# A change to a kernel

A Trainium2 kernel in raw Bass. Each change is traced through the code before it is run; then its result is given, and at the end why.

## The inputs

From the reference program:

~~~python
D_MODEL = 2048
BATCH = 1
SEQ = 256
DEPTH = 2
DEC_BATCH = 8
DEC_SEQ = 4
PAST_LEN = 1024
PAGE_SIZE = 128
N_EVEN = (DEPTH + 1) // 2
N_ODD = DEPTH // 2
W_A = D_MODEL // 2
H_A = 8
DH_A = W_A // H_A
MOBA_BLOCK = 256
MOBA_TOPK = 3
Q_CHUNK = 16
W_B = D_MODEL // 2
POOL_WINDOWS = (2, 4, 8, 16)
N_POOL = len(POOL_WINDOWS)
GW_B = W_B // N_POOL
POOL_HIST = max(POOL_WINDOWS) - 1
W_C = D_MODEL
H_C = 8
DH_C = W_C // H_C
MLSTM_CHUNK = 64
F_BIAS = 3.0
EPS = 1e-6
kernel_name = 'moba_pool_mlstm_hybrid_step'
_drawn_inputs = setup_inputs
def setup_inputs(seed: int = 0) -> dict:
    key = jax.random.key(seed)
    ks = jax.random.split(key, 24)
    f32 = jnp.float32
    n_pages = PAST_LEN // PAGE_SIZE
    n_used = DEC_BATCH * n_pages
    n_phys = n_used + max(1, n_used // 4)
    page_table = jax.random.permutation(ks[0], n_phys)[:n_used].reshape(DEC_BATCH, n_pages).astype(jnp.int32)
    nrm = lambda k, shp, s=1.0: jax.random.normal(k, shp, f32) * s
    return {
        'x_prompt': nrm(ks[1], (BATCH, SEQ, D_MODEL)),
        'x_sample': nrm(ks[2], (DEC_BATCH, DEC_SEQ, D_MODEL)),
        'cache_k': nrm(ks[3], (N_EVEN, n_phys, PAGE_SIZE, H_A, DH_A)),
        'cache_v': nrm(ks[4], (N_EVEN, n_phys, PAGE_SIZE, H_A, DH_A)),
        'state_pool': nrm(ks[5], (N_EVEN, DEC_BATCH, POOL_HIST, W_B)),
        'state_C': nrm(ks[6], (N_ODD, DEC_BATCH, H_C, DH_C, DH_C), DH_C ** -0.5),
        'state_n': nrm(ks[7], (N_ODD, DEC_BATCH, H_C, DH_C), 0.5),
        'state_m': nrm(ks[8], (N_ODD, DEC_BATCH, H_C), 0.5),
        'page_table': page_table,
        'c_prompt': nrm(ks[9], (BATCH, D_MODEL)),
        'c_sample': nrm(ks[10], (DEC_BATCH, D_MODEL)),
        'ada_w': nrm(ks[11], (DEPTH, D_MODEL, 3 * D_MODEL), 0.5 * D_MODEL ** -0.5),
        'ada_b': nrm(ks[12], (DEPTH, 3 * D_MODEL), 0.01),
        'norm_pre': 1.0 + nrm(ks[13], (DEPTH, D_MODEL), 0.05),
        'norm_post': 1.0 + nrm(ks[14], (DEPTH, D_MODEL), 0.05),
        'w_in_even': nrm(ks[15], (N_EVEN, D_MODEL, 4 * W_A + 2 * W_B), D_MODEL ** -0.5),
        'pool_w': nrm(ks[16], (N_EVEN, N_POOL, GW_B, GW_B), GW_B ** -0.5),
        'pool_scale': 1.0 + nrm(ks[17], (N_EVEN, W_B), 0.1),
        'w_out_even': nrm(ks[18], (N_EVEN, W_A + W_B, D_MODEL), (W_A + W_B) ** -0.5),
        'w_in_odd': nrm(ks[19], (N_ODD, D_MODEL, 5 * W_C + 2 * H_C), D_MODEL ** -0.5),
        'b_igate': nrm(ks[20], (N_ODD, H_C), 0.1),
        'b_fgate': F_BIAS + nrm(ks[21], (N_ODD, H_C), 0.5),
        'head_norm': 1.0 + nrm(ks[22], (N_ODD, W_C), 0.05),
        'w_out_odd': nrm(ks[23], (N_ODD, W_C, D_MODEL), W_C ** -0.5),
    }
def setup_inputs(seed=0):
    import zlib
    import numpy as np
    out = dict(_drawn_inputs(seed))
    spreads = {}
    factors = {}
    for name, (base, spread) in spreads.items():
        noise = np.random.default_rng([zlib.crc32(name.encode()), seed]).standard_normal(out[name].shape)
        drawn = base * np.exp(spread * noise) if base else spread * noise
        out[name] = __import__('jax').numpy.asarray(drawn.astype(out[name].dtype))
    for name, factor in factors.items():
        out[name] = (out[name] * factor).astype(out[name].dtype)
    return out
~~~

## The kernel

This version passes the check below. Parts that the changes do not touch are left out, as marked.

~~~python
import math
from contextlib import ExitStack, contextmanager
import concourse.bass as bass
from concourse import mybir
F32 = mybir.dt.float32
F32R = mybir.dt.float32r
I32 = mybir.dt.int32
ALU = mybir.AluOpType
ACT = mybir.ActivationFunctionType
AX = mybir.AxisListType
P = 128
D = 2048
KC = D // P
TP, SB, ST = 256, 8, 4
TS = SB * ST
NT = TP + TS
NC = 1 + SB
H = 8
DH = 128
WA = H * DH
PAGES, PAGE = 8, 128
PAST = PAGES * PAGE
# ... lines 23 to 25 left out
HIST = 15
GW = 256
DC = 256
EPS = 1e-6
# ... lines 30 to 38 stand in the diff
CONST = {}
_at = 0
for _n, _w in (("ident", P), ("dist", 384), ("slope", H), ("cneg", 384), ("sbias", PAST), ("own", SB * TS), ("sneg", TS),
# ... lines 42 to 45 left out
def slab_plan():
    first, slot, uses, before = {}, [], [], []
    last, count = {}, {}
    for name, kind in PHASES:
        first[name] = len(slot)
        for s in SLOTS_FOR[kind] * TRIPS[kind]:
# ... lines 52 to 70 left out
def trunk_kernel(nc, A, OUT):
    first, slot, uses, before = slab_plan()
    ctx = ExitStack()
    with ctx:
        def sb(name, shape, dt=F32):
            return ctx.enter_context(nc.sbuf_tensor(name, shape, dt))
        def sem(name):
            return ctx.enter_context(nc.semaphore(name))
        wbuf = sb("wbuf", [P, 2, KC, GW])
# ... lines 80 to 83 left out
        xT = sb("xT", [P, KC, NT])
        yT = sb("yT", [P, KC, NT])
# ... lines 86 to 89 left out
        scT = sb("scT", [P, KC, NC])
        rstd = sb("rstd", [P, NT])
# ... lines 92 to 107 left out
            def take(self, rows, *dims):
                n = math.prod(dims)
                ap = arena[0:rows, self.at:self.at + n]
                self.at += n
                assert self.at <= arena_words, self.at
                if len(dims) == 2:
                    return ap.rearrange("p (a b) -> p a b", b=dims[1])
                if len(dims) == 3:
                    return ap.rearrange("p (a b c) -> p a b c", b=dims[1], c=dims[2])
                return ap
        bank = [ctx.enter_context(nc.psum_tensor(f"bank{i}", [P, 512], F32)) for i in range(4)]
        pair = [ctx.enter_context(nc.psum_tensor(f"pair{i}", [P, 1024], F32)) for i in range(2)]
        bank += [pair[0][:, 0:512], pair[0][:, 512:1024], pair[1][:, 0:512], pair[1][:, 512:1024]]
        proj = bank[0:2]
        w_loaded = [[sem(f"w_loaded{s}{half}") for half in "ab"] for s in range(2)]
        hi_ready = sem("hi_ready")
        lo_ready = sem("lo_ready")
# ... lines 125 to 127 left out
        proj_free = sem("proj_free")
        act_order, dve_order = sem("act_order"), sem("dve_order")
        phase_met = sem("phase_met")
        small_loaded = sem("small_loaded")
        ptab_loaded = sem("ptab_loaded")
        stored = sem("stored")
        block = ctx.enter_context(nc.Block())
        pe, act, dve, pool, sp = nc.tensor, nc.scalar, nc.vector, nc.gpsimd, nc.sync
        class Own:
# ... lines 137 to 156 left out
            def turns(self, start, end, **per):
                with self.eng.Fori(start, end) as i:
                    self.turn = ((i - start) if start else i, per)
                    for name, c in self.counts.items():
                        c.enter(*self.turn_of(name))
                    yield i
                    did = {n: c.k for n, c in self.counts.items() if c.k}
                    assert did == per, f"a turn raises {did}"
                    for c in self.counts.values():
                        c.leave(end - start)
                    self.turn = None
        AO, VO = Own(act, act_order), Own(dve, dve_order)
        def apart(eng):
            eng.wait_ge(small_loaded, 16 * N_SMALL)
        n_store = [0]
        def store(out, in_, slow=False):
            n_store[0] += 1
            act.dma_start(out, in_, allow_slow_non_contiguous=slow).then_inc(stored, 16)
        S = {}
# ... lines 176 to 182 stand in the diff
        signals("ga_exp", "gb_exp", "scores", "x_max", "p_exp", "p_ready", "pt_turned",
                "pt_read", "ktok_turned", "ktok_read", "vtok_turned", "vtok_read", "att_out", "att_read")
        signals("hist_turned", "hist_read", "u_turned", "u_read", "d_ready", "pool_out", "pool_read", "pool_loaded")
        signals("qk_kept", "silu_gb", "gate_done", "cp_stored", "kt_turned", "kt_read_act", "kt_read_dve", "s_scores", "s_read", "s_max", "s_exp", "s_ready", "s_turned", "s_pt", "s_out", "s_out_read", "qm_ready", "v_used", "s_rows", "s_rows_read")
        k_loaded = [sem(f"k_loaded{s}") for s in range(KD)]
        v_loaded = [sem(f"v_loaded{s}") for s in range(VD)]
        signals("gate_sums", "g_ln", "gl_ready", "rows_ready", "cw_turned", "cw_read", "wg_loaded", "sn_loaded",
                "m0_loaded", "gx")
        signals("rm", "nm_bc", "kt_t", "kt_r", "vt_t", "vt_r", "st", "e_in", "e_exp", "w_ready", "bc2", "bc2_r",
# ... lines 192 to 194 left out
        c_stored = [sem(f"c_stored{s}") for s in range(8)]
        signals("y_turned", "y_read")
        def wview(w):
            return w.rearrange("(kc p) n -> p kc n", p=P)
        w_ada = [wview(A["ada_w"][l, :, :]) for l in range(2)]
        w_even = wview(A["w_in_even"][0, :, :])
        w_out = [wview(A["w_out_even"][0, :, :]), wview(A["w_out_odd"][0, :, :])]
        w_odd = wview(A["w_in_odd"][0, :, :])
        kpage = A["cache_k"][0].rearrange("g t h d -> t g (h d)")
        vpage = A["cache_v"][0].rearrange("g t h d -> t g (h d)")
        stateC = A["state_C"][0].rearrange("b h (v p) d -> p b h v d", p=P)
        outC = OUT["C_sample"][0].rearrange("b h (v p) d -> p b h v d", p=P)
        EVEN_COL = [j * WA for j in range(6)]
        ODD_COL = [0, D, 2 * D, 3 * D, 4 * D]
# ... lines 209 to 219 stand in the diff
        early_at = ar.at
        ar.at = mod_at
        sq = ar.take(P, KC, NT)
        ar = Arena()
# ... lines 224 to 226 left out
        vtok_s = ar.take(TS, WA)
        sample_at = ar.at
        gbs = ar.take(P, 8, NT)
        even_common = ar.at
        ktok_s = ar.take(TS, WA)
# ... lines 232 to 242 left out
        ar.at = even_common
        hist = ar.take(120, WA)
# ... lines 245 to 247 left out
        dT = ar.take(P, 2, NT)
        pw = ar.take(P, 8, GW)
# ... lines 250 to 256 stand in the diff
        XW = PAST + TS
        sx = [ar.take(TS, XW)]
        pT = ar.take(P, 9 * TS)
        so = ar.take(TS, WA)
        sstat = ar.take(TS, 16)
        ar = Arena()
        cring = ar.take(P, 8, 2 * DC)
# ... lines 264 to 294 left out
        ar.at = early_at
# ... lines 296 to 298 left out
        ar.at = mod_at
        gr.update({n: ar.take(H, NT) for n in ("ig", "lf", "t1", "b", "c", "M")})
        ar.at = e_at
# ... lines 302 to 305 left out
        split_before, split_first, n_split = [], {}, 0
# ... lines 307 to 315 left out
        def load_slab(n, src, turns=0):
            for half in range(2):
                b = before[n]
                if b is not None and kind_of[b] == "ada":
                    sp.wait_ge(proj_ready, turns * 4 + (2 * b + half + 1))
                elif b is not None:
                    sp.wait_ge(lo_ready, turns * (4 * len(SLOTS_FOR[kind_of[b]])) + (4 * split_before[b] + 2 * (half + 1)))
                sp.dma_start(wbuf[:, slot[n], 8 * half:8 * half + 8, :], src[:, 8 * half:8 * half + 8, :]).then_inc(w_loaded[slot[n]][half], 16)
        def load_first(name, source):
            for j in range(len(SLOTS_FOR[KINDS[name]])):
                load_slab(first[name] + j, source(0, j))
# ... lines 327 to 336 left out
        def load_odd():
            base, per = first["odd"], 5
            for j in range(per):
                load_slab(base + j, cols(w_odd, ODD_COL[j]))
                if j == 2:
                    sp.wait_ge(phase_met, 12)
                    for b in range(SB):
                        sp.dma_start(cring[:, b, :].rearrange("p (v d) -> p v d", v=2), stateC[:, b, 0, :, :]).then_inc(c_loaded[b], 16)
            with sp.Fori(1, H) as h:
                for j in range(per):
                    load_slab(base + per + j, cols(w_odd, h * GW + ODD_COL[j]), h - 1)
                    if j == 3:
                        for b in range(SB):
                            sp.wait_ge(c_stored[b], h * 16)
                            sp.dma_start(cring[:, b, :].rearrange("p (v d) -> p v d", v=2),
                                         stateC[:, b, bass.ds(h, 1), :, :].rearrange("p h v d -> p (h v) d")).then_inc(c_loaded[b], 16)
        @block.sync
        def _(eng):
# ... lines 355 to 362 stand in the diff
                    if not (first_turn and j < depth):
                        sp.wait_ge(freed, b * (PAGES * per_page) + (j + 1 - depth) * per_page)
                    page = sp.value_load(ptab[0:1, bass.ds(b * PAGES + j, 1)], min_val=0, max_val=79)
                    sp.dma_start(ring[:, j % depth, :], cache[:, bass.ds(page, 1), :].rearrange("t g x -> t (g x)"))\
# ... lines 367 to 377 stand in the diff
            load_phase("out1", lambda i, j: cols(w_out[1], i * (2 * GW) + j * GW))
        @block.gpsimd
        def _(eng):
            with pool.Fori(0, H) as h:
                for b in range(SB):
                    pool.wait_ge(S["c_new"], h * SB + (b + 1))
                    pool.dma_start(outC[:, b, bass.ds(h, 1), :, :].rearrange("p h v d -> p (h v) d"),
                                   cring[:, b, :].rearrange("p (v d) -> p v d", v=2)).then_inc(c_stored[b], 16)
            for b in range(SB):
                pool.wait_ge(c_stored[b], 16 * H)
        def slab_count(n0, i, per_phase, j):
            return i * per_phase + (n0 + j)
        def turn(out, in_, rows, width):
            return pe.transpose(out, in_, ident[0:rows, 0:rows])
        @block.tensor
        def _(eng):
            def product(phase, i, j):
                per, n = len(SLOTS_FOR[KINDS[phase]]), first[phase] + j
                for q in range(4):
                    pe.wait_ge(h_lo_ready, 4 * in_phase[phase] + q + 1)
                    pe.wait_ge(lo_ready, quarter(phase, i, j, q))
                    for mt in range(2):
                        if q == 0:
                            pe.wait_ge(proj_free, i * (2 * per) + (2 * n + mt + PF - 1))
# ... lines 402 to 411 left out
            def product_c(phase, i, j):
                n = first[phase] + j
                s = slot[n]
                for kc in range(KC):
                    if kc % 8 == 0:
                        pe.wait_ge(w_loaded[s][kc // 8], i * 16 + 16 * uses[n])
                    if kc == 0:
                        pe.wait_ge(proj_free, i * 4 + (2 * n + PF - 2))
                    last = pe.matmul(proj[j][0:NC, 0:GW], scT[:, kc, :], wbuf[:, s, kc, :], start=kc == 0, stop=kc == KC - 1)
                    if kc % 8 == 7:
                        last.then_inc(proj_ready, 1)
            def turn_mod(l):
                pe.wait_ge(proj_free, 2 * (first[f"ada{l}"] + 2 * TRIPS["ada"]) + PF)
                for c in range(48):
                    last = turn(bank[2][:, c * NC:(c + 1) * NC], mod_rows[l][:, c * P:(c + 1) * P], NC, P)
                last.then_inc(S["mod_turned"], 1)
            def wait_read(phase, i, j):
                pe.wait_ge(proj_free, i * (2 * len(SLOTS_FOR[KINDS[phase]])) + (2 * (first[phase] + j) + 2 + PF))
            def sum_squares(key, t):
                for q in range(4):
                    pe.wait_ge(S["x_squared"], 4 * norm[key] + q + 1)
                    for c in range(4 * q, 4 * q + 4):
                        last = pe.matmul(bank[4][:, 0:NT], ones[:, :], t[:, c, :], start=c == 0, stop=c == KC - 1)
                last.then_inc(S["x_summed"], 1)
            def meet(own_last, value):
                pe.wait_ge(own_last, value)
                pe.sem_inc(phase_met, 1)
# ... lines 439 to 444 stand in the diff
                b = bank[6 + c % 2]
# ... lines 446 to 459 stand in the diff
            meet(S["mod_turned"], 1)
            pe.wait_ge(phase_met, 3)
            with pe.Fori(0, TRIPS["even"]) as g:
                product("even", g, 0)
                product("even", g, 1)
                product("even", g, 2)
                wait_read("even", g, 1)
# ... lines 467 to 481 left out
                for hh in range(2):
                    pe.wait_ge(S["p_ready"], g * 2 + (hh + 1))
                    for k in range(3):
                        last = turn(bank[6 + hh][:, k * P:(k + 1) * P], xs[hh][:, k * P:(k + 1) * P], P, P)
                    last.then_inc(S["pt_turned"], 1)
                product("even", g, 5)
# ... lines 488 to 492 left out
                    last = pe.matmul(bank[2][:, hh * TP + P:(hh + 1) * TP], v[:, 1, :], pts[hh][:, TP:384], start=False, stop=True,
                                     skip_group_check=True)
# ... lines 495 to 509 stand in the diff
                    pe.wait_ge(S["hist_read"], 2)
                if g == 1:
# ... lines 512 to 520 left out
            pe.wait_ge(phase_met, 9)
            def turn_page(b, j):
                pe.wait_ge(k_loaded[j % KD], b * (16 * PAGES // KD) + 16 * (j // KD + 1))
                pe.wait_ge(S["kt_read_act"], b * PAGES + (j + 1))
                pe.wait_ge(S["kt_read_dve"], b * PAGES + (j + 1))
                for hh in range(2):
                    for h in range(4):
                        last = turn(bank[hh][:, h * P:(h + 1) * P], kring[:, j % KD, (4 * hh + h) * P:(4 * hh + h + 1) * P], P, P)
                    last.then_inc(S["kt_turned"], 1)
            def sample_scores(b):
# ... lines 531 to 533 left out
                for j in range(PAGES):
                    pe.wait_ge(S["kt_read_act"], b * PAGES + (j + 2))
                    pe.wait_ge(S["kt_read_dve"], b * PAGES + (j + 2))
# ... lines 537 to 544 left out
            def sample_values(b):
# ... lines 546 to 550 left out
                turn(bank[3][0:TS, PAGES * TS:(PAGES + 1) * TS], sx[0][:, PAST:XW], TS, TS).then_inc(S["s_turned"], 1)
                pe.wait_ge(S["s_pt"], b + 1)
                for j in range(PAGES):
                    pe.wait_ge(v_loaded[j % VD], b * (16 * PAGES // VD) + 16 * (j // VD + 1))
# ... lines 555 to 573 left out
            pe.wait_ge(phase_met, 12)
# ... lines 575 to 577 left out
            sum_squares("post0", sq)
            pe.wait_ge(proj_free, 2 * first["ada1"] + PF)
            with pe.Fori(0, TRIPS["ada"] // 2) as i:
                for j in range(2):
                    product_c("ada1", i, j)
            sum_squares("pre1", yT)
            with pe.Fori(TRIPS["ada"] // 2, TRIPS["ada"]) as i:
                for j in range(2):
                    product_c("ada1", i, j)
            turn_mod(1)
            pe.wait_ge(S["wg_loaded"], 16)
            pe.wait_ge(S["sn_loaded"], 16)
# ... lines 590 to 598 stand in the diff
            for k, r in enumerate((gr["c"], gr["w"])):
                for s in range(3):
                    n = P if s < 2 else TS
                    last = turn(bank[5][0:n, 24 * k + 8 * s:24 * k + 8 * s + 8], r[:, s * P:s * P + n], H, n)
            last.then_inc(S["cw_turned"], 1)
            pe.wait_ge(S["cw_read"], 1)
            with pe.Fori(0, H) as h:
                product("odd", h, 0)
# ... lines 607 to 612 left out
                wait_read("odd", h, 1)
# ... lines 614 to 626 left out
                wait_read("odd", h, 2)
# ... lines 628 to 712 left out
            for dc in range(2):
                turn(bank[4][0:64, dc * P:(dc + 1) * P], nnew[:, dc, :], P, 64)
                last = turn(bank[2][0:H, dc * P:(dc + 1) * P], nprm[:, dc, :], P, H)
            last.then_inc(S["n_turned"], 1)
            with pe.Fori(0, TRIPS["out"]) as i:
# ... lines 718 to 727 stand in the diff
                    last = turn(bank[5 + k % 2][0:rows_, c * P:(c + 1) * P], xT[:, 4 * f + c, tc * P:tc * P + rows_], P, rows_)
                last.then_inc(S["y_turned"], 1)
        @block.scalar
        def _(eng):
            A1 = AO.link
            def high(phase, i, j, quarters):
                n = first[phase] + j
                s = slot[n]
                for q in quarters:
                    act.wait_ge(w_loaded[s][q // 2], i * (16 * SLOTS_FOR[KINDS[phase]].count(s)) + 16 * uses[n])
                    act.wait_ge(unit_used, quarter(phase, i, j, q))
                    A1(act.activation(w_hi[:, q, :, :], wbuf[:, s, 4 * q:4 * q + 4, :], ACT.Copy), hi_ready)
# ... lines 740 to 749 left out
            def high_h(phase, ready=None):
                for q in range(4):
                    if ready:
                        ready(q)
                    A1(act.activation(h_hi[:, 4 * q:4 * q + 4, :], yT[:, 4 * q:4 * q + 4, :], ACT.Copy), h_hi_ready)
            def squares(key, src, dst):
                for q in range(4):
                    A1(act.activation(dst[:, 4 * q:4 * q + 4, :], src[:, 4 * q:4 * q + 4, :], ACT.Square), S["x_squared"])
            def root(key, summed, n):
                act.wait_ge(S["x_summed"], norm[key] + 1)
                A1(act.activation(rstd[:, :], summed, ACT.Ln, bias=eps, scale=1.0 / n))
                A1(act.activation(rstd[:, :], rstd[:, :], ACT.Exp, scale=-0.5), S["x_rstd"])
# ... lines 762 to 769 stand in the diff
            act.dma_start(prow[64:72, 1, :], A["pool_scale"].rearrange("l (c p) -> (l c) p", p=P)).then_inc(small_loaded, 16)
# ... lines 771 to 798 stand in the diff
            kout = OUT["k_prompt"][0, 0].rearrange("(c p) h d -> p c (h d)", p=P)
            vout = OUT["v_prompt"][0, 0].rearrange("(c p) h d -> p c (h d)", p=P)
            with AO.turns(0, TRIPS["even"], hi_ready=24, proj_free=12, ktok_read=1, vtok_read=1, ga_exp=1, gb_exp=1, p_exp=2, pt_read=2, act_order=8) as g:
                act.wait_ge(S["qk_kept"], g + 1)
                evacuate("even", g, 0, into(zq))
                evacuate("even", g, 1, into(zk))
                evacuate("even", g, 2, into(zv))
                def tokens(tok, tok_s, turned, read, out):
                    act.wait_ge(S[turned], g + 1)
                    act.wait_ge(stored, g * 32 + (16 if tok is ktok else 32))
                    A1(act.activation(tok[:, :, :].rearrange("p a n -> p (a n)"), bank[4][:, :], ACT.Copy))
                    A1(act.activation(tok_s[:, bass.ds(g * GW, GW)], bank[5][0:TS, 0:GW], ACT.Copy), S[read])
                    act.dma_start(out[:, :, bass.ds(g * GW, GW)], tok[:, :, :]).then_inc(stored, 16)
# ... lines 812 to 837 left out
            even_stored = 16 * 2 * TRIPS["even"] + 16
            act.wait_ge(stored, even_stored)
            for name, tok in (("k_sample", ktok_s), ("v_sample", vtok_s)):
                store(OUT[name][0].rearrange("b t h d -> (b t) (h d)"), tok[:, :])
            act.wait_ge(stored, even_stored + 32)
            act.sem_inc(phase_met, 1)
            act.wait_ge(phase_met, 6)
            act.dma_start(hist[:, :], A["state_pool"][0].rearrange("b j c -> (b j) c")).then_inc(S["pool_loaded"], 16)
            act.dma_start(pw[:, :, :], A["pool_w"][0].rearrange("g (c p) d -> p (g c) d", p=P)).then_inc(S["pool_loaded"], 16)
            store(OUT["pool_sample"][0][:, 0:HIST - ST, :], A["state_pool"][0][:, ST:HIST, :])
            act.wait_ge(S["u_turned"], 1)
# ... lines 849 to 853 left out
            act.wait_ge(stored, even_stored + 32 + 16 * (2 + SB))
            act.sem_inc(phase_met, 1)
            act.wait_ge(phase_met, 9)
            def halves(b):
                for j in range(PAGES):
                    act.wait_ge(S["kt_turned"], b * (2 * PAGES) + (2 * j + 1))
# ... lines 860 to 873 left out
            act.sem_inc(phase_met, 1)
            act.wait_ge(phase_met, 12)
            act.dma_start(wg[:, :, :], w_odd[:, :, 5 * D:5 * D + 2 * H]).then_inc(S["wg_loaded"], 16)
            act.dma_start(snin[:, :], A["state_n"][0].rearrange("b h d -> (b h) d")).then_inc(S["sn_loaded"], 16)
            act.dma_start(gr["w"][:, 0:SB], A["state_m"][0].rearrange("b h -> h b"), allow_slow_non_contiguous=True).then_inc(S["m0_loaded"], 16)
            def read_mix(phase):
                def outs(i, j):
                    return lambda mt, b: A1(act.activation(yT[:, bass.ds(i * 4 + (2 * j + mt), 1), :].rearrange("p a t -> p (a t)"), b[:, 0:NT], ACT.Copy), proj_free)
                with AO.turns(0, TRIPS["out"] - 1, proj_free=4, hi_ready=8) as i:
                    for j in range(2):
                        evacuate(phase, i, j, outs(i, j))
                i = TRIPS["out"] - 1
                for j in range(2):
                    evacuate(phase, i, j, outs(i, j), more=j == 0)
            high_h("out0")
            read_mix("out0")
            squares("post0", yT, sq)
            root("post0", bank[4][:, 0:NT], D)
# ... lines 892 to 906 stand in the diff
            act.wait_ge(S["gl_ready"], 1)
            A1(act.activation(rows[:, NT:3 * NT], rows[:, NT:3 * NT], ACT.Exp))
            A1(act.activation(gr["w"][:, :], gr["w"][:, :], ACT.Exp), S["rows_ready"])
            store(OUT["m_prompt"][0].rearrange("a h -> h a"), gr["t1"][:, TP - 1:TP])
            store(OUT["m_sample"][0].rearrange("b h -> h b"), gr["t1"][:, TP:NT].rearrange("h (b t) -> h b t", t=ST)[:, :, ST - 1], slow=True)
            act.wait_ge(stored, even_stored + 16 * n_store[0])
            n_store.append(even_stored + 16 * n_store[0])
            cp_stored = S["cp_stored"]
            with AO.turns(0, H, hi_ready=20, hs_squared=1, proj_free=10, kt_r=1, vt_r=1, e_exp=1, bc2_r=1, smp_r=1, ct_r=SB, ns_read=1, cp_read=1, act_order=4) as h:
                for j, z in enumerate((oz["q"], oz["k"])):
                    evacuate("odd", h, j, lambda mt, b: A1(act.activation(z[:, mt, :], b[:, 0:NT], ACT.Copy, scale=KSCALE if j else 1.0), proj_free))
# ... lines 918 to 949 left out
                A1(act.activation(hsq[:, :, :], yT[:, bass.ds(h * 2, 2), :], ACT.Square), S["hs_squared"])
# ... lines 951 to 953 left out
            high_h("out1", lambda q: act.wait_ge(S["hs_done"], 2 * q + 2))
# ... lines 955 to 957 left out
            store(OUT["n_sample"][0].rearrange("b h d -> (b h) d"), nout[:, :, :].rearrange("p a n -> p (a n)"))
            store(OUT["n_prompt"][0, 0], npout[:, :, :].rearrange("p a n -> p (a n)"))
# ... lines 960 to 975 stand in the diff
        def _(eng):
            V1 = VO.link
            def wide(ap, n):
                return ap.unsqueeze(2).broadcast_to([ap.shape[0], ap.shape[1], n])
            def over(ap, n):
                return ap.unsqueeze(1).broadcast_to([ap.shape[0], n, ap.shape[1]])
# ... lines 982 to 988 stand in the diff
                    dve.wait_ge(hi_ready, quarter(phase, i, j, q))
                    V1(dve.tensor_tensor(w_lo[:, q, :, :], wbuf[:, s, 4 * q:4 * q + 4, :], w_hi[:, q, :, :].bitcast(F32), ALU.subtract), lo_ready)
            def low_h(phase, q):
                dve.wait_ge(h_hi_ready, 4 * in_phase[phase] + q + 1)
                c = slice(4 * q, 4 * q + 4)
                V1(dve.tensor_tensor(h_lo[:, c, :], yT[:, c, :], h_hi[:, c, :].bitcast(F32), ALU.subtract), h_lo_ready)
            def low_mix_rest(phase):
                with VO.turns(0, TRIPS["out"] - 1, lo_ready=8) as i:
                    low(phase, i, 1)
                    low(phase, i + 1, 0)
                low(phase, TRIPS["out"] - 1, 1)
            def prepare(l):
                dve.wait_ge(S["mod_turned"], l + 1)
                m = modT[:, 48 * l:48 * (l + 1), :]
                V1(dve.tensor_tensor(m, bank[2][:, 0:48 * NC].rearrange("p (c n) -> p c n", n=NC), wide(adab[:, 48 * l:48 * (l + 1)], NC), ALU.add))
# ... lines 1004 to 1027 stand in the diff
            V1(dve.memset(ones[:, :], 1.0), S["ones_set"])
            dve.wait_ge(S["prm_turned"], 1)
            V1(dve.tensor_copy(prm[:, :], bank[5][:, 0:184]))
            dve.wait_ge(S["c_exp"], 1)
# ... lines 1032 to 1047 stand in the diff
                low("even", g, 2)
                dve.wait_ge(proj_free, g * 12 + (2 * first["even"] + 4 + PF))
                V1(dve.tensor_copy(qTs[:, bass.ds(g * 2, 2), :], zq[:, :, TP:NT]))
                V1(dve.tensor_copy(kTs[:, bass.ds(g * 2, 2), :], zk[:, :, TP:NT]), S["qk_kept"])
                low("even", g, 3)
                for hh in range(2):
                    dve.wait_ge(S["scores"], g * 2 + (hh + 1))
                    V1(dve.scalar_tensor_tensor(out=xs[hh][:, :], in0=const("dist"), scalar=const("slope")[:, bass.ds(g * 2 + hh, 1)],
                                                in1=bank[2 + hh][:, 0:384], op0=ALU.mult, op1=ALU.add))
# ... lines 1057 to 1079 left out
            dve.sem_inc(phase_met, 1)
            dve.wait_ge(phase_met, 6)
# ... lines 1082 to 1093 left out
            for g, w in enumerate(WINDOWS):
# ... lines 1095 to 1115 left out
                if g == 0:
                    dve.wait_ge(S["u_turned"], 1)
# ... lines 1118 to 1120 left out
            dve.sem_inc(phase_met, 1)
            dve.wait_ge(phase_met, 9)
# ... lines 1123 to 1127 left out
            def scores_of(b, first_turn):
# ... lines 1129 to 1131 left out
                for j in range(PAGES):
                    dve.wait_ge(S["kt_turned"], b * (2 * PAGES) + (2 * j + 2))
# ... lines 1134 to 1166 left out
            dve.sem_inc(phase_met, 1)
            dve.wait_ge(phase_met, 12)
            dve.wait_ge(S["m0_loaded"], 16)
            V1(dve.memset(m0[:, 0:TP], 0.0))
            V1(dve.tensor_copy(m0[:, TP:NT].rearrange("h (b t) -> h b t", t=ST), wide(gr["w"][:, 0:SB], ST)))
            for q in range(4):
# ... lines 1173 to 1182 stand in the diff
            V1(dve.scalar_tensor_tensor(out=gr["M"][:, :], in0=gr["t1"][:, :], scalar=-1.0, in1=gr["t1"][:, :], op0=ALU.mult, op1=ALU.max), S["gx"])
            dve.wait_ge(S["g_ln"], 1)
            V1(dve.scalar_tensor_tensor(out=gr["lf"][:, :], in0=gr["t1"][:, :], scalar=0.0, in1=gr["w"][:, :], op0=ALU.min, op1=ALU.subtract))
            V1(dve.tensor_tensor_scan(gr["b"][:, :], const("keep", H), gr["lf"][:, :], 0.0, ALU.mult, ALU.add))
            V1(dve.tensor_tensor(gr["c"][:, :], gr["ig"][:, :], gr["b"][:, :], ALU.subtract))
            V1(dve.tensor_tensor_scan(gr["M"][:, :], const("cut", H), gr["c"][:, :], 0.0, ALU.add, ALU.max))
            V1(dve.tensor_tensor(gr["M"][:, :], gr["M"][:, :], m0[:, :], ALU.max))
            V1(dve.tensor_tensor(gr["t1"][:, :], gr["b"][:, :], gr["M"][:, :], ALU.add))
# ... lines 1191 to 1203 left out
            dve.wait_ge(stored, n_store[1])
# ... lines 1205 to 1214 left out
            with VO.turns(0, H, lo_ready=20, hs_read=1, rm=1, wc_ready=1, e_in=1, kw_ready=1, w_ready=1, qi_ready=1, km_ready=SB, ws_ready=1, c_new=SB,
# ... lines 1216 to 1265 left out
                dve.wait_ge(proj_free, h * 10 + (2 * first["odd"] + 8 + PF))
# ... lines 1267 to 1273 left out
                dve.wait_ge(proj_free, h * 10 + (2 * first["odd"] + 10 + PF))
# ... lines 1275 to 1345 left out
~~~

## The check

Each version is built for the chip and then run in the instruction-level simulator with its race detector on. The run must end, and the outputs must be finite and agree with the reference within bounds. A version can fail by a data race, a semaphore race, a deadlock, NaN or inf, wrong values, a read of memory that it has not written, or a refusal by the build. The simulator fills memory that was never written with NaN and refuses most reads of bytes that still belong to an earlier tile.

## Change 1, to the kernel above

~~~diff
--- before.py
+++ after.py
@@ -30,9 +30,9 @@
 BIG = 1e30
 SCALE = DH ** -0.5
 KSCALE = DC ** -0.5
-KD, VD = 4, 2
+KD, VD = 4, 4
 PF = 4
-N_SMALL = 12
+N_SMALL = 10
 SLOTS_FOR = dict(ada=(0, 1), even=(0, 1, 0, 1, 0, 1), out=(0, 1), odd=(0, 1, 0, 1, 0))
 TRIPS = dict(ada=12, even=4, out=4, odd=8)
 PHASES = (("ada0", "ada"), ("even", "even"), ("out0", "out"), ("ada1", "ada"), ("odd", "odd"), ("out1", "out"))
@@ -176,7 +176,7 @@
         def signals(*names):
             for n in names:
                 S[n] = sem(n)
-        signals("c_exp", "c_silu", "c_turned", "c_read", "prm_turned", "x_turned", "x_read", "ones_set")
+        signals("x_loaded", "c_exp", "c_silu", "c_turned", "c_read", "prm_turned", "x_turned", "x_read", "ones_set")
         signals("x_squared", "x_summed", "x_rstd", "norm_done")
         norm = dict(pre0=0, post0=1, pre1=2, post1=3)
         signals("mod_turned")
@@ -209,11 +209,12 @@
         ar = Arena()
         xin = ar.take(P, 2, D)
         xsin = ar.take(TS, D)
+        rows_at = ar.at
+        mod_rows = [ar.take(NC, 3 * D)]
+        prow = ar.take(P, 2, P)
+        ar.at = rows_at
         cin = ar.take(NC, D)
         cexp = ar.take(NC, D)
-        prow = ar.take(P, 2, P)
-        ar.at = 0
-        mod_rows = [ar.take(NC, 3 * D)]
         mod_at = 4096 + 576
         ar.at = mod_at
         mod_rows.append(ar.take(NC, 3 * D))
@@ -250,7 +251,7 @@
         utok = ar.take(HIST, WA)
         ustok = ar.take(TS, WA)
         ar.at = sample_at
-        kring = ar.take(P, KD, WA)
+        kring = wbuf[:, 1, :, :].rearrange("p k n -> p (k n)").rearrange("p (a b) -> p a b", a=KD)
         vring = ar.take(P, VD, WA)
         ktp = [ar.take(P, 2, 512) for _ in range(2)]
         qm = [ar.take(P, H * (TS + ST))]
@@ -355,8 +356,8 @@
             load_phase("ada0", lambda i, j: cols(w_ada[0], i * (2 * GW) + j * GW))
             load_phase("even", lambda i, j: cols(w_even, i * GW + EVEN_COL[j]))
             out0_source = lambda i, j: cols(w_out[0], i * (2 * GW) + j * GW)
-            load_first("out0", out0_source)
-            sp.wait_ge(phase_met, 9)
+            load_slab(first["out0"], out0_source(0, 0))
+            sp.wait_ge(lo_ready, 4 * split_before[first["out0"]])
             sp.wait_ge(ptab_loaded, 16)
             def load_pages(b, ring, depth, cache, loaded, freed, per_page, first_turn):
                 for j in range(PAGES):
@@ -367,11 +368,14 @@
                       .then_inc(loaded[j % depth], 16)
             load_pages(0, kring, KD, kpage, k_loaded, S["kt_turned"], 2, True)
             load_pages(1, kring, KD, kpage, k_loaded, S["kt_turned"], 2, False)
+            sp.wait_ge(phase_met, 9)
             load_pages(0, vring, VD, vpage, v_loaded, S["v_used"], 1, True)
             with sp.Fori(2, SB) as b:
                 load_pages(b, kring, KD, kpage, k_loaded, S["kt_turned"], 2, False)
                 load_pages(b - 1, vring, VD, vpage, v_loaded, S["v_used"], 1, False)
             load_pages(SB - 1, vring, VD, vpage, v_loaded, S["v_used"], 1, False)
+            sp.wait_ge(S["kt_turned"], 2 * PAGES * SB)
+            load_slab(first["out0"] + 1, out0_source(0, 1))
             load_rest("out0", out0_source)
             load_phase("ada1", lambda i, j: cols(w_ada[1], i * (2 * GW) + j * GW))
             load_odd()
@@ -439,6 +443,15 @@
             pe.wait_ge(small_loaded, 16 * N_SMALL)
             turn(bank[5][:, 0:96], prow[0:96, 0, :], 96, P)
             turn(bank[5][:, 96:184], prow[0:88, 1, :], 88, P).then_inc(S["prm_turned"], 1)
+            pe.wait_ge(S["c_silu"], 1)
+            for c in range(KC):
+                last = turn(bank[2][:, c * NC:(c + 1) * NC], cin[:, c * P:(c + 1) * P], NC, P)
+            last.then_inc(S["c_turned"], 1)
+            pe.wait_ge(S["c_read"], 1)
+            with pe.Fori(0, TRIPS["ada"] // 2) as i:
+                for j in range(2):
+                    product_c("ada0", i, j)
+            pe.wait_ge(S["x_loaded"], 32)
             for c in range(KC):
                 if c >= 2:
                     pe.wait_ge(S["x_read"], c - 1)
@@ -446,14 +459,12 @@
                 turn(b[:, 0:P], xin[:, 0, c * P:(c + 1) * P], P, P)
                 turn(b[:, P:2 * P], xin[:, 1, c * P:(c + 1) * P], P, P)
                 turn(b[:, TP:NT], xsin[:, c * P:(c + 1) * P], TS, P).then_inc(S["x_turned"], 1)
-            pe.wait_ge(S["c_silu"], 1)
-            for c in range(KC):
-                last = turn(bank[2][:, c * NC:(c + 1) * NC], cin[:, c * P:(c + 1) * P], NC, P)
-            last.then_inc(S["c_turned"], 1)
             pe.wait_ge(S["ones_set"], 1)
+            with pe.Fori(TRIPS["ada"] // 2, TRIPS["ada"] - 2) as i:
+                for j in range(2):
+                    product_c("ada0", i, j)
             sum_squares("pre0", yT)
-            pe.wait_ge(S["c_read"], 1)
-            with pe.Fori(0, TRIPS["ada"]) as i:
+            with pe.Fori(TRIPS["ada"] - 2, TRIPS["ada"]) as i:
                 for j in range(2):
                     product_c("ada0", i, j)
             turn_mod(0)
@@ -495,15 +506,15 @@
                 last.then_inc(S["att_out"], 1)
             meet(S["att_out"], TRIPS["even"])
             pe.wait_ge(phase_met, 6)
+            for c in range(8):
+                turn(pair[0][0:HIST, c * P:(c + 1) * P], yT[:, 8 + c, TP - HIST:TP], P, HIST)
+                last = turn(pair[1][0:TS, c * P:(c + 1) * P], yT[:, 8 + c, TP:NT], P, TS)
+            last.then_inc(S["u_turned"], 1)
             pe.wait_ge(S["pool_loaded"], 32)
             for c in range(8):
                 b = bank[2 + c // 4]
                 last = turn(b[:, (c % 4) * 120:(c % 4 + 1) * 120], hist[:, c * P:(c + 1) * P], 120, P)
             last.then_inc(S["hist_turned"], 1)
-            for c in range(8):
-                turn(pair[0][0:HIST, c * P:(c + 1) * P], yT[:, 8 + c, TP - HIST:TP], P, HIST)
-                last = turn(pair[1][0:TS, c * P:(c + 1) * P], yT[:, 8 + c, TP:NT], P, TS)
-            last.then_inc(S["u_turned"], 1)
             for g in range(4):
                 pe.wait_ge(S["d_ready"], g + 1)
                 if g == 0:
@@ -590,9 +601,10 @@
             for dc in range(2):
                 last = turn(bank[4][:, dc * 64:(dc + 1) * 64], snin[:, dc * P:(dc + 1) * P], 64, P)
             last
-            pe.wait_ge(S["norm_done"], norm["pre1"] + 1)
-            for k in range(2):
-                for kc in range(KC):
+            for kc in range(KC):
+                if kc % 4 == 0:
+                    pe.wait_ge(S["norm_done"], 4 * norm["pre1"] + kc // 4 + 1)
+                for k in range(2):
                     last = pe.matmul(bank[2 + k][0:H, 0:NT], wg[:, kc, k * H:(k + 1) * H], yT[:, kc, :], start=kc == 0, stop=kc == KC - 1)
             last.then_inc(S["gate_sums"], 1)
             pe.wait_ge(S["rows_ready"], 1)
@@ -718,10 +730,10 @@
                 for j in range(2):
                     product("out1", i, j)
             sum_squares("post1", sq)
-            pe.wait_ge(S["norm_done"], norm["post1"] + 1)
             for k in range(12):
-                tc, f = k // 4, k % 4
+                f, tc = k // 3, k % 3
                 rows_ = P if tc < 2 else TS
+                pe.wait_ge(S["norm_done"], 4 * norm["post1"] + f + 1)
                 if k >= 2:
                     pe.wait_ge(S["y_read"], k - 1)
                 for c in range(4):
@@ -762,8 +774,6 @@
             act.dma_start(cin[0:1, :], A["c_prompt"]).then_inc(small_loaded, 16)
             act.dma_start(cin[1:NC, :], A["c_sample"]).then_inc(small_loaded, 16)
             act.dma_start(cst[:, :], A["constants"]).then_inc(small_loaded, 16)
-            act.dma_start(xin[:, :, :], A["x_prompt"][0].rearrange("(c p) d -> p c d", p=P)).then_inc(small_loaded, 16)
-            act.dma_start(xsin[:, :], A["x_sample"].rearrange("b t d -> (b t) d")).then_inc(small_loaded, 16)
             act.dma_start(prow[0:96, 0, :], A["ada_b"].rearrange("l (c p) -> (l c) p", p=P)).then_inc(small_loaded, 16)
             act.dma_start(prow[0:32, 1, :], A["norm_pre"].rearrange("l (c p) -> (l c) p", p=P)).then_inc(small_loaded, 16)
             act.dma_start(prow[32:64, 1, :], A["norm_post"].rearrange("l (c p) -> (l c) p", p=P)).then_inc(small_loaded, 16)
@@ -771,28 +781,36 @@
             act.dma_start(prow[72:88, 1, :], A["head_norm"].rearrange("l (c p) -> (l c) p", p=P)).then_inc(small_loaded, 16)
             act.dma_start(bif[:, 0:1], A["b_igate"].rearrange("a h -> h a")).then_inc(small_loaded, 16)
             act.dma_start(bif[:, 1:2], A["b_fgate"].rearrange("a h -> h a")).then_inc(small_loaded, 16)
+            act.dma_start(xin[:, :, :], A["x_prompt"][0].rearrange("(c p) d -> p c d", p=P)).then_inc(S["x_loaded"], 16)
+            act.dma_start(xsin[:, :], A["x_sample"].rearrange("b t d -> (b t) d")).then_inc(S["x_loaded"], 16)
             act.dma_start(ptab[:, :], A["page_table"].rearrange("b (g a) -> a (b g)", a=1)).then_inc(ptab_loaded, 16)
             for s, n in ((proj_free, PF), (S["kt_read_act"], 1), (S["cp_read"], 1), (S["hs_squared"], 1)):
                 AO.credit(s, n)
             act.sem_inc(unit_used, 4)
             act.wait_ge(small_loaded, 16 * N_SMALL)
             A1(act.activation(cexp[:, :], cin[:, :], ACT.Exp, scale=-1.0), S["c_exp"])
-            act.wait_ge(S["x_read"], KC)
-            squares("pre0", xT, yT)
-            root("pre0", bank[4][:, 0:NT], D)
             def read_mod(phase, layer, i, j):
                 n = first[phase] + j
                 act.wait_ge(proj_ready, i * 4 + (2 * n + 2))
                 for mt in range(2):
                     A1(act.activation(mod_rows[layer][:, bass.ds(i * (4 * P) + (2 * j + mt) * P, P)], proj[j][0:NC, mt * P:(mt + 1) * P], ACT.Copy),
                        proj_free)
-            with AO.turns(0, TRIPS["ada"], proj_free=4) as i:
+            half = TRIPS["ada"] // 2
+            with AO.turns(0, half, proj_free=4) as i:
+                for j in range(2):
+                    read_mod("ada0", 0, i, j)
+            act.wait_ge(S["x_read"], KC)
+            squares("pre0", xT, yT)
+            with AO.turns(half, TRIPS["ada"] - 2, proj_free=4) as i:
+                for j in range(2):
+                    read_mod("ada0", 0, i, j)
+            root("pre0", bank[4][:, 0:NT], D)
+            with AO.turns(TRIPS["ada"] - 2, TRIPS["ada"], proj_free=4) as i:
                 for j in range(2):
                     read_mod("ada0", 0, i, j)
             act.sem_inc(phase_met, 1)
             high("even", 0, 0, range(4))
-            act.wait_ge(S["norm_done"], norm["pre0"] + 1)
-            high_h("even")
+            high_h("even", lambda q: act.wait_ge(S["norm_done"], 4 * norm["pre0"] + q + 1))
             act.wait_ge(phase_met, 3)
             def into(z):
                 return lambda mt, b: A1(act.activation(z[:, mt, :], b[:, 0:NT], ACT.Copy), proj_free)
@@ -892,15 +910,14 @@
             with AO.turns(0, TRIPS["ada"] // 2, proj_free=4) as i:
                 for j in range(2):
                     read_mod("ada1", 1, i, j)
-            act.wait_ge(S["norm_done"], norm["post0"] + 1)
+            act.wait_ge(S["norm_done"], 4 * norm["post0"] + 4)
             squares("pre1", xT, yT)
             root("pre1", bank[4][:, 0:NT], D)
             with AO.turns(TRIPS["ada"] // 2, TRIPS["ada"], proj_free=4) as i:
                 for j in range(2):
                     read_mod("ada1", 1, i, j)
             high("odd", 0, 0, range(4))
-            act.wait_ge(S["norm_done"], norm["pre1"] + 1)
-            high_h("odd")
+            high_h("odd", lambda q: act.wait_ge(S["norm_done"], 4 * norm["pre1"] + q + 1))
             act.wait_ge(S["gx"], 1)
             A1(act.activation(gr["w"][:, :], gr["M"][:, :], ACT.Exp, scale=-1.0))
             A1(act.activation(gr["w"][:, :], gr["w"][:, :], ACT.Ln, bias=1.0), S["g_ln"])
@@ -960,16 +977,18 @@
             read_mix("out1")
             squares("post1", yT, sq)
             root("post1", bank[4][:, 0:NT], D)
-            act.wait_ge(S["norm_done"], norm["post1"] + 1)
+            stage_free = []
             yout = [OUT["y_prompt"][0, 0:P, :], OUT["y_prompt"][0, P:TP, :], OUT["y_sample"].rearrange("b t d -> (b t) d")]
-            flat = [t[:, :, :].rearrange("p a t -> p (a t)") for t in (yT, sq)]
             for k in range(12):
-                tc, f = k // 4, k % 4
+                f, tc = k // 3, k % 3
                 n = P if tc < 2 else TS
-                stage = flat[k // 8][0:n, (k % 8) * 512:(k % 8 + 1) * 512]
+                stage = sq.rearrange("p a t -> p (a t)")[0:n, k % 9 * 512:(k % 9 + 1) * 512]
+                if k >= 9:
+                    act.wait_ge(stored, stage_free[k - 9])
                 act.wait_ge(S["y_turned"], k + 1)
                 A1(act.activation(stage, bank[5 + k % 2][0:n, :], ACT.Copy), S["y_read"])
                 store(yout[tc][:, f * 512:(f + 1) * 512], stage)
+                stage_free.append(even_stored + 16 * n_store[0])
             act.wait_ge(stored, even_stored + 16 * n_store[0])
             act.wait_ge(cp_stored, 16 * H + 16)
         @block.vector
@@ -982,7 +1001,7 @@
             def batches(t):
                 return t[:, :, TP:NT].rearrange("p c (b t) -> p c b t", t=ST)
             def by_batch(m):
-                return m[:, :, 1:NC].unsqueeze(3).broadcast_to([P, KC, SB, ST])
+                return m[:, :, 1:NC].unsqueeze(3).broadcast_to([P, m.shape[1], SB, ST])
             def low(phase, i, j):
                 s = slot[first[phase] + j]
                 for q in range(4):
@@ -1004,24 +1023,33 @@
                 V1(dve.scalar_tensor_tensor(out=m[:, 16:32, :], in0=m[:, 16:32, :], scalar=1.0, in1=wide(npre[:, 16 * l:16 * l + 16], NC),
                                             op0=ALU.add, op1=ALU.mult))
                 V1(dve.tensor_tensor(m[:, 32:48, :], m[:, 32:48, :], wide(npost[:, 16 * l:16 * l + 16], NC), ALU.mult))
-            def pre_norm(l):
+            def pre_norm(l, phase):
                 m = modT[:, 48 * l:48 * (l + 1), :]
                 dve.wait_ge(S["x_rstd"], norm[f"pre{l}"] + 1)
                 V1(dve.tensor_tensor(yT[:, :, :], xT[:, :, :], over(rstd[:, :], KC), ALU.mult))
+                low(phase, 0, 0)
                 prepare(l)
-                for c in range(KC):
-                    V1(dve.tensor_scalar(yT[:, c, 0:TP], yT[:, c, 0:TP], m[:, 16 + c, 0:1], m[:, c, 0:1], ALU.mult, ALU.add))
-                V1(dve.tensor_tensor(batches(yT), batches(yT), by_batch(m[:, 16:32, :]), ALU.mult))
-                V1(dve.tensor_tensor(batches(yT), batches(yT), by_batch(m[:, 0:16, :]), ALU.add), S["norm_done"])
+                for q in range(4):
+                    y = yT[:, 4 * q:4 * q + 4, :]
+                    for c in range(4 * q, 4 * q + 4):
+                        V1(dve.tensor_scalar(yT[:, c, 0:TP], yT[:, c, 0:TP], m[:, 16 + c, 0:1], m[:, c, 0:1], ALU.mult, ALU.add))
+                    V1(dve.tensor_tensor(batches(y), batches(y), by_batch(m[:, 16 + 4 * q:20 + 4 * q, :]), ALU.mult))
+                    V1(dve.tensor_tensor(batches(y), batches(y), by_batch(m[:, 4 * q:4 * q + 4, :]), ALU.add), S["norm_done"])
+                    if q:
+                        low_h(phase, q - 1)
+                low_h(phase, 3)
             def post_norm(l):
                 m = modT[:, 48 * l:48 * (l + 1), :]
                 dve.wait_ge(S["x_rstd"], norm[f"post{l}"] + 1)
-                V1(dve.tensor_tensor(yT[:, :, :], yT[:, :, :], over(rstd[:, :], KC), ALU.mult))
-                for c in range(KC):
-                    V1(dve.scalar_tensor_tensor(out=xT[:, c, 0:TP], in0=yT[:, c, 0:TP], scalar=m[:, 32 + c, 0:1], in1=xT[:, c, 0:TP],
-                                                op0=ALU.mult, op1=ALU.add))
-                V1(dve.tensor_tensor(batches(yT), batches(yT), by_batch(m[:, 32:48, :]), ALU.mult))
-                V1(dve.tensor_tensor(batches(xT), batches(xT), batches(yT), ALU.add), S["norm_done"])
+                for q in range(4):
+                    c4 = slice(4 * q, 4 * q + 4)
+                    y, x = yT[:, c4, :], xT[:, c4, :]
+                    V1(dve.tensor_tensor(y, y, over(rstd[:, :], 4), ALU.mult))
+                    for c in range(4 * q, 4 * q + 4):
+                        V1(dve.scalar_tensor_tensor(out=xT[:, c, 0:TP], in0=yT[:, c, 0:TP], scalar=m[:, 32 + c, 0:1], in1=xT[:, c, 0:TP],
+                                                    op0=ALU.mult, op1=ALU.add))
+                    V1(dve.tensor_tensor(batches(y), batches(y), by_batch(m[:, 32 + 4 * q:36 + 4 * q, :]), ALU.mult))
+                    V1(dve.tensor_tensor(batches(x), batches(x), batches(y), ALU.add), S["norm_done"])
             for s, n in ((S["att_read"], 1), (S["qk_kept"], 1), (S["silu_gb"], 1), (S["kt_read_dve"], 1), (S["s_read"], 1), (S["s_out_read"], 1),
                          (S["num_read"], 1), (S["den_read"], 1), (S["gate_done"], 1), (stored, 16), (S["cp_stored"], 16)):
                 VO.credit(s, n)
@@ -1032,16 +1060,13 @@
             V1(dve.tensor_scalar(cexp[:, :], cexp[:, :], 1.0, None, ALU.add))
             V1(dve.reciprocal(cexp[:, :], cexp[:, :]))
             V1(dve.tensor_tensor(cin[:, :], cin[:, :], cexp[:, :], ALU.mult), S["c_silu"])
+            dve.wait_ge(S["c_turned"], 1)
+            V1(dve.tensor_copy(scT[:, :, :].rearrange("p a n -> p (a n)"), bank[2][:, 0:KC * NC]), S["c_read"])
             for c in range(KC):
                 dve.wait_ge(S["x_turned"], c + 1)
                 V1(dve.tensor_copy(xT[:, c, :], bank[6 + c % 2][:, 0:NT]), S["x_read"])
-            dve.wait_ge(S["c_turned"], 1)
-            V1(dve.tensor_copy(scT[:, :, :].rearrange("p a n -> p (a n)"), bank[2][:, 0:KC * NC]), S["c_read"])
             dve.sem_inc(phase_met, 1)
-            low("even", 0, 0)
-            pre_norm(0)
-            for q in range(4):
-                low_h("even", q)
+            pre_norm(0, "even")
             dve.wait_ge(phase_met, 3)
             with VO.turns(0, TRIPS["even"], lo_ready=24, qk_kept=1, x_max=2, p_ready=2, silu_gb=1, att_read=1, dve_order=17) as g:
                 low("even", g, 1)
@@ -1173,10 +1198,7 @@
                 low_h("out0", q)
             low_mix_rest("out0")
             post_norm(0)
-            low("odd", 0, 0)
-            pre_norm(1)
-            for q in range(4):
-                low_h("odd", q)
+            pre_norm(1, "odd")
             dve.wait_ge(S["gate_sums"], 1)
             V1(dve.tensor_scalar(gr["ig"][:, :], bank[2][0:H, 0:NT], bif[:, 0:1], None, ALU.add))
             V1(dve.tensor_scalar(gr["t1"][:, :], bank[3][0:H, 0:NT], bif[:, 1:2], None, ALU.add))
~~~

### Trace

1. The hunks in order.
 - Constants: `VD` 2→4, `N_SMALL` 12→10.
 - A new semaphore `x_loaded`.
 - Arena: `mod_rows[0]` and `prow` move to `rows_at`, over `cin` and `cexp`.
 - `kring` becomes `wbuf` slot 1.
 - SP: only out0 slab 0 is loaded early, K pages start before `phase_met` 9, and slab 1 comes after `kt_turned` 128.
 - PE: ada0 is split 6/4/2 around the x transposes and `sum_squares`; u turns precede hist turns; gate matmuls are interleaved; the final turns go f-major.
 - ACT: x loads signal `x_loaded`, ada0 is split to match, `norm_done` is per quarter, output stages all live in `sq` with a `stage_free` list.
 - DVE: norms run by quarters, `low`/`low_h` sit inside `pre_norm`, and the scT copy precedes the x copies.

2. `N_SMALL`. The DMAs left on `small_loaded` are cin twice, cst, ada_b, norm_pre, norm_post, pool_scale, head_norm and bif twice: 10, so 160. The x loads give `x_loaded` 32, and PE waits for 32. Both counts are full totals.

3. Arena. xin is 0..4096 and xsin 4096..6144. `mod_rows[0]` is 6144..12288, prow 12288..12544, cin 6144..8192, cexp 8192..10240. Can ACT overwrite cin too early? `read_mod` waits `proj_ready`, which follows PE's `c_read` wait, which follows `c_turned` and DVE's last cexp read. That chain closes it. xin stays clear of ada0's rows, so reading x late is safe. Even-phase writers come after `phase_met` 3, to which PE adds only after `mod_turned`. prow ends 2304 words higher than before; the arena size is left out, and nothing printed shows it exceeded.

4. ada0 progress. `proj_free` starts at 4. At i=0 PE needs 2 and 4; at i=1, 6 and 8, supplied by turn 0's reads. After six turns it stands at 28, and i=6 needs 26 and 28. PE turns x meanwhile: c=0 and 1 go free, then `x_read` c-1 comes from DVE, which has already finished `c_read`. ACT waits `x_read` 16, squares, then reads i=6..9. PE sums before i=10; ACT does `root` before reading i=10. PE at i=11 needs 46, raised by ACT after `root`, whose `x_summed` is already issued. No cycle appears.

5. `kring`. Slot 1 holds 16*256 = 4096 words, which equals 4*1024. SP waits `lo_ready >= 4 * split_before[first["out0"]]`; `slot` unrolls all trips, so this is 4*24 = 96, every even slab. Each `low` follows its `hi_ready`, so ACT and DVE have both left slot 1. Is slab 1 of out0 needed during sampling? Its high and low run in `read_mix` and `low_mix_rest`, after the sample phase. Its load waits for 2*8*8 = 128, exactly the last transpose of the last page, so slot 1 is free by then.

6. `vring` with depth 4. For b=1, j=0 SP waits `v_used` 8-3 = 5: page 4 of b=0 has been consumed, and it used slot 0. PE waits b*32 + 16*(j//4+1): 16, 32, then 48. Each slot has its own semaphore and its next load follows the use, so the count cannot be met by another page. The loads still follow `phase_met` 9.

7. `norm_done` now rises 4 per norm: pre0 reaches 4, post0 8, pre1 12, post1 16. `high_h` waits 4*norm+q+1, PE's gate product waits 9..12, and pre1 squares wait 8. In `pre_norm`, `low_h(phase, 0)` comes after quarter 1 and needs `high_h` q=0, released by quarter 0's signal. No cycle. `low` there needs ACT's `high`, issued after the ada turns, and those do not wait on it. `by_batch` takes `m.shape[1]` = 4, which matches the slices. PE's write to bank 2 after signal 9 follows `prepare`'s read.

8. Pool hunk. u turns write pair[0] and pair[1], banks 4..7; hist turns write banks 2 and 3. Both follow `phase_met` 6, and each is read after its own signal. Nothing crosses.

9. Output turns. k gives f=k//3, tc=k%3; PE waits 12+f+1 and reads chunks 4f..4f+3, which that quarter of post_norm has finished. `sq` has 4608 words, so nine stages of 512 fit exactly. Its first overwrite follows `root`'s `x_summed`, so PE's reads of the squares are over.

10. Stage reuse. k=9 reuses the bytes of k=0. The guard is `act.wait_ge(stored, stage_free[k - 9])`, with `stage_free.append(even_stored + 16 * n_store[0])` taken just after each store. Let B be the value once all stores before this loop are complete. Then `stage_free[0]` = B+16, while stores k=0..8 have all been issued without waiting, for a full total of B+144. Does `stored >= B+16` mean that store 0 has landed? Every store adds 16 to the same `stored`. `n_sample` and `n_prompt`, issued just before, add to it too, with no printed wait between.

11. Could one issuing queue order those completions? The Trainium skill's page on DMA bandwidth and descriptors says that completion is not FIFO per issuing engine, that up to 16 engines each post increments independently, and that two in-flight DMAs sharing one semaphore can meet a wait meant for the first. The stores also differ in shape: 128-row prompt stages beside 32-row sample stages. B+16 can therefore be made of increments from stores 1..8 while store 0 still reads `sq[:, 0:512]`. k=10 and k=11 repeat it at B+32 and B+48.

12. Is another ordering present? `y_turned` and `y_read` concern banks 5 and 6, and PE never observes the stores. The older `stored` waits differ: in `tokens`, g*32+16 or +32 (with the 16 credit) equals the total of everything issued so far, and `even_stored + 32` and the last wait are totals too. The new wait is the only printed partial one on `stored`. Nothing closes it.

13. Weighing. The moved buffers, the early pages and the split norms all close on printed waits. The partial wait at k=9 stands with many stores in flight on one semaphore. The forecast is a semaphore race report there; the same gap could be named as a data race on the `sq` stage, ACT's write against a DMA read, but the ambiguous wait is met first. A pass would need the simulator to treat stores of one queue as completing in order.

Verdict before the run: it fails with a semaphore race (chance of passing: 17 in 100).

### Result

The version failed with a semaphore race.

~~~text
SemaphoreRace: Activation (I-6482) waits for semaphore $116 stored >= 416, which can be met by Activation (I-6265) (incremented it to 384), Activation (I-6266) (incremented it to 400), Activation (I-6448) (incremented it to 416) and also by Activation (I-6472) (incremented it to 512), Activation (I-6476) (incremented it to 528), Activation (I-6480) (incremented it to 544): on hardware the wait may pass after either.
~~~

## Trying a fix

Step 10 found this fault. The message's `stored >= 416` is the k=9 wait on `stage_free[0]`: 384 and 400 match `n_sample` and `n_prompt`, 416 store 0. The interchangeable 512, 528 and 544 are stores 6, 7 and 8. A repair must wait for all nine issued stores.

~~~diff
--- before.py
+++ after.py
@@ -984,6 +984,6 @@
                 n = P if tc < 2 else TS
                 stage = sq.rearrange("p a t -> p (a t)")[0:n, k % 9 * 512:(k % 9 + 1) * 512]
-                if k >= 9:
-                    act.wait_ge(stored, stage_free[k - 9])
+                if k == 9:
+                    act.wait_ge(stored, stage_free[-1])
                 act.wait_ge(S["y_turned"], k + 1)
                 A1(act.activation(stage, bank[5 + k % 2][0:n, :], ACT.Copy), S["y_read"])
~~~

At k=9 `stage_free[-1]` is 544, the total of every store issued so far, so no increment can stand in for another. Stages 0, 1 and 2 are then all free, and k=10 and k=11 need no wait. Stores 9 to 11 are ordered after it, and the last wait is still a total. No deadlock arises, since stores 0 to 8 need nothing later. A second fault hidden by the first, or a wrong value, remains the main risk. Chance of passing: 87 in 100.

The patched version passed the check.

The run confirms that the full total cures the fault; the patched version was not run on a chip. Its price is overlap: k=9 needs only store 0, yet waits for stores 1 to 8 as well. "A repair must wait for all nine issued stores" is too strong: a semaphore for each reused stage, or other free memory, would also do. The split norms and moved buffers stay.

## Why change 1 failed

The rule is from the message and from the Trainium skill's page on DMA bandwidth and descriptors: a count shared by DMAs in flight shows that an earlier one has finished only at their full total. Before the change, `flat[k // 8]` gave all twelve stages their own bytes in `yT` and `sq`, so none was reused. By that page a chip can be harmed too, with wrong output rows (not run).

The trace in hindsight. The forecast was right, and for the reported cause. Steps 10 and 11 decided it: a reused stage, one shared semaphore and a partial value.

Step 3 is false at "prow ends 2304 words higher than before": prow ended at 6144 + 2048 + 2048 + 256 = 10496 and now ends at 12544, so it is 2048 words higher. Step 1 is loose where it puts `prow` "over `cin` and `cexp`": only `mod_rows[0]` lies over them, and `prow` begins at 12288, above the end of `cexp` at 10240.

Step 5's 96 rests on the left-out lines that fill `split_before`, and step 3's space check on the unseen arena size. The patched version keeps both and passes, which settles them for the check. The failing run had already settled the doubt in step 13: at this wait the checker does not take the increments of stores of one queue on one semaphore as landing in order.

To carry over. When a change reuses a staging buffer behind a DMA store's semaphore, compare the waited value with the total of all stores that may have been issued on it by then; a value below that total does not show that the earlier store finished, unless the stores that it does not count are issued only after the counted ones have finished.
